# A change to a kernel

A Trainium2 kernel in raw Bass. Each change is traced through the code before it is run; then its result is given, and at the end why.

## The inputs

From the reference program:

~~~python
D_MODEL = 2048
BATCH = 1
SEQ = 256
DEPTH = 2
DEC_BATCH = 8
DEC_SEQ = 1
PAST_LEN = 2048
PAGE_SIZE = 128
N_A_LAYERS = DEPTH // 2
N_B_LAYERS = DEPTH - N_A_LAYERS
DN_HEAD_DIM = 128
DN_QK_HEADS = D_MODEL // 128
DN_V_HEADS = 2 * DN_QK_HEADS
DN_KEY_DIM = DN_QK_HEADS * DN_HEAD_DIM
DN_VAL_DIM = DN_V_HEADS * DN_HEAD_DIM
DN_CONV_DIM = 2 * DN_KEY_DIM + DN_VAL_DIM
DN_CONV_W = 4
DN_CHUNK = 64
DN_IN_DIM = DN_CONV_DIM + DN_VAL_DIM + 2 * DN_V_HEADS
SWA_HEAD_DIM = 64
SWA_HEADS = D_MODEL // SWA_HEAD_DIM
SWA_KV_HEADS = SWA_HEADS // 8
SWA_GROUP = SWA_HEADS // SWA_KV_HEADS
SWA_Q_DIM = SWA_HEADS * SWA_HEAD_DIM
SWA_KV_DIM = SWA_KV_HEADS * SWA_HEAD_DIM
WINDOW = 128
ATTN_SCALE = SWA_HEAD_DIM ** -0.5
REL_BUCKETS = 32
REL_MAX_DIST = 128
D_FF = -(-8 * D_MODEL // (3 * 256)) * 256
EPS = 1e-6
kernel_name = 'yoco_gated_deltanet_swa_sink_step'
_drawn_inputs = setup_inputs
def setup_inputs(seed: int = 0) -> dict:
    key = jax.random.key(seed)
    ks = jax.random.split(key, 24)
    def nrm(k, shape, scale):
        return jax.random.normal(k, shape, jnp.float32) * scale
    D = D_MODEL
    dt = jnp.exp(jax.random.uniform(ks[11], (N_A_LAYERS, DN_V_HEADS), jnp.float32,
                                    minval=math.log(1e-3), maxval=math.log(1e-1)))
    return {
        'x_prompt': nrm(ks[0], (BATCH, SEQ, D), 1.0),
        'x_sample': nrm(ks[1], (DEC_BATCH, DEC_SEQ, D), 1.0),
        'state_delta': nrm(ks[2], (N_A_LAYERS, DEC_BATCH, DN_V_HEADS, DN_HEAD_DIM, DN_HEAD_DIM), 0.05),
        'state_conv': nrm(ks[3], (N_A_LAYERS, DEC_BATCH, DN_CONV_W - 1, DN_CONV_DIM), 1.0),
        'cache_k_win': nrm(ks[4], (DEC_BATCH, WINDOW, SWA_KV_HEADS, SWA_HEAD_DIM), 1.0),
        'cache_v_win': nrm(ks[5], (DEC_BATCH, WINDOW, SWA_KV_HEADS, SWA_HEAD_DIM), 1.0),
        'norm_mix': 1.0 + nrm(ks[6], (DEPTH, D), 0.05),
        'norm_ffn': 1.0 + nrm(ks[7], (DEPTH, D), 0.05),
        'w_in_a': nrm(ks[8], (N_A_LAYERS, D, DN_IN_DIM), D ** -0.5),
        'conv_w_a': nrm(ks[9], (N_A_LAYERS, DN_CONV_W, DN_CONV_DIM), DN_CONV_W ** -0.5),
        'a_log': jnp.log(jax.random.uniform(ks[10], (N_A_LAYERS, DN_V_HEADS), jnp.float32, minval=1.0, maxval=16.0)),
        'dt_bias': dt + jnp.log(-jnp.expm1(-dt)),
        'gnorm_a': 1.0 + nrm(ks[12], (N_A_LAYERS, DN_HEAD_DIM), 0.05),
        'w_out_a': nrm(ks[13], (N_A_LAYERS, DN_VAL_DIM, D), DN_VAL_DIM ** -0.5),
        'norm_kv': 1.0 + nrm(ks[14], (D,), 0.05),
        'w_kv': nrm(ks[15], (D, 2 * SWA_KV_DIM), D ** -0.5),
        'w_q_b': nrm(ks[16], (N_B_LAYERS, D, SWA_Q_DIM), D ** -0.5),
        'w_o_b': nrm(ks[17], (N_B_LAYERS, SWA_Q_DIM, D), SWA_Q_DIM ** -0.5),
        'sinks': nrm(ks[18], (N_B_LAYERS, SWA_HEADS), 0.5),
        'rel_bias': nrm(ks[19], (REL_BUCKETS, SWA_HEADS), 0.5),
        'w_gate_up': nrm(ks[20], (DEPTH, D, 2 * D_FF), D ** -0.5),
        'w_down': nrm(ks[21], (DEPTH, D_FF, D), D_FF ** -0.5),
        'norm_final': 1.0 + nrm(ks[22], (D,), 0.05),
    }
def setup_inputs(seed=0):
    import zlib
    import numpy as np
    out = dict(_drawn_inputs(seed))
    spreads = {}
    factors = {'sinks': 6.522}
    for name, (base, spread) in spreads.items():
        noise = np.random.default_rng([zlib.crc32(name.encode()), seed]).standard_normal(out[name].shape)
        drawn = base * np.exp(spread * noise) if base else spread * noise
        out[name] = __import__('jax').numpy.asarray(drawn.astype(out[name].dtype))
    for name, factor in factors.items():
        out[name] = (out[name] * factor).astype(out[name].dtype)
    return out
~~~

## The kernel

This version passes the check below. Parts that the changes do not touch are left out, as marked.

~~~python
from contextlib import ExitStack
import concourse.bass as bass
import numpy as np
from concourse import mybir
ALU = mybir.AluOpType
ACT = mybir.ActivationFunctionType
AX = mybir.AxisListType
F32 = mybir.dt.float32
F32R = mybir.dt.float32r
ds = bass.ds
P = 128
HP = P // 2
QP = P // 4
EPS = 1e-6
CHUNK = 128
RAW = 4
ELEMS = 1024
# ... lines 18 to 36 stand in the diff
    c = np.concatenate([c, h], axis=1)
    dist = 2 * WINDOW - 1 - np.arange(3 * WINDOW)
    exact = BUCKETS // 2
    far = exact + (np.log(np.maximum(dist, exact).astype(np.float32) / exact)
                   / np.log(np.float32(WINDOW / exact)) * (BUCKETS - exact)).astype(np.int32)
    bucket = np.where(dist < exact, dist, np.minimum(far, BUCKETS - 1))
# ... lines 43 to 49 stand in the diff
              w_gate_up, w_down, norm_final, masks_in, buckets_in,
              y_prompt, y_sample, delta_p, conv_p, kwin_p, vwin_p, delta_s, conv_s, kwin_s, vwin_s):
    D = x_prompt.shape[2]
    NP = x_prompt.shape[1]
    NB = x_sample.shape[0]
    T = NP + NB
    KT = D // P
    VH = state_delta.shape[2]
# ... lines 58 to 63 left out
    HD = cache_k.shape[3]
# ... lines 65 to 96 left out
    with ctx:
        def sb(name, shape, dt=F32, stack=ctx):
            return stack.enter_context(nc.sbuf_tensor(name, shape, dt))
        def sem(name):
            return ctx.enter_context(nc.semaphore(name))
        lower = [ctx.enter_context(nc.psum_tensor(f"bank{i}", [P, 512], F32)) for i in range(4)]
        upper = ctx.enter_context(nc.psum_tensor("upper", [P, 4, 512], F32))
        bank = lower + [upper[:, i, :] for i in range(4)]
        B = bank[4:]
# ... lines 106 to 116 stand in the diff
        h_lo = sb("h_lo", [P, KT, T], F32R)
        w_raw = sb("w_raw", [P, RAW, ELEMS])
        w_hi = sb("w_hi", [P, SPL, ELEMS], F32R)
        w_lo = sb("w_lo", [P, SPL, ELEMS], F32R)
        rstd = sb("rstd", [P, T])
        norm_sq = sb("norm_sq", [P, 2, T])
        norm_h = sb("norm_h", [P, 2, T])
        dl = ExitStack()
        with dl:
# ... lines 126 to 133 left out
            tab_eb = sd("tab_eb", [P, VH, 3])
            gc_rows = sd("gc_rows", [VH, NP])
            setup = ExitStack()
            with setup:
# ... lines 138 to 140 left out
                ba = su("ba", [VH, 8, T])
# ... lines 142 to 144 left out
                gb_pad = su("gb_pad", [VH, 2, P])
# ... lines 146 to 158 left out
            with tail:
                def st_(name, shape, dt=F32):
                    return sb(name, shape, dt, tail)
# ... lines 162 to 165 left out
                qk = st_("qk", [P, 2, T])
# ... lines 167 to 174 left out
                Pa = st_("Pa", [P, 4, HP])
# ... lines 176 to 181 left out
                Xm = st_("Xm", [P, 4, HP])
# ... lines 183 to 186 left out
                S1 = st_("S1", [P, 2, P])
                S2 = st_("S2", [P, 2, P])
# ... lines 189 to 203 stand in the diff
                sc_b = st_("sc_b", [P, 4])
                sc_n = st_("sc_n", [P, 2])
                sc_e = st_("sc_e", [P, 4])
                sc_eg = st_("sc_eg", [P, 2, NB])
# ... lines 208 to 214 stand in the diff
            a_hi = sb("a_hi", [P, FT, T], F32R, low)
            a_lo = sb("a_lo", [P, FT, T], F32R, low)
            x_res = sb("x_res", [P, KT, T], F32, low)
            f_pair = sb("f_pair", [P, 4, T], F32, low)
            f_gate, f_h = f_pair[:, 0:2, :], f_pair[:, 2:4, :]
            f_sq = sb("f_sq", [P, 4, T], F32, low)
            part = sb("part", [P, 4, T], F32, low)
# ... lines 222 to 284 left out
        ba_dve = sem("ba_dve")
        tables_done = sem("tables_done")
# ... lines 287 to 323 left out
        qn_ready = sem("qn_ready")
        v_turned = sem("v_turned")
# ... lines 326 to 332 stand in the diff
        et_pre = sem("et_pre")
        et_exp = sem("et_exp")
# ... lines 335 to 343 left out
        seq_pe = sem("seq_pe")
        seq_act = sem("seq_act")
        seq_dve = sem("seq_dve")
        qdec_ready = sem("qdec_ready")
        prompt_state_stored = sem("prompt_state_stored")
        dec_padded = sem("dec_padded")
        dec_pe = sem("dec_pe")
        dec_act = sem("dec_act")
        dec_dve = sem("dec_dve")
        s_loaded = sem("decode_state_landed")
        s_stored = sem("decode_state_stored")
        outer_pe = sem("outer_pe")
        outer_dve = sem("outer_dve")
# ... lines 357 to 416 left out
        def bc(ap, dim, n):
            shape = list(ap.shape)
            return ap.unsqueeze(dim).broadcast_to(shape[:dim] + [n] + shape[dim:])
# ... lines 420 to 431 left out
        def tiles(pe, c, tl, part=None, cut=6, ends=None, own=False):
# ... lines 433 to 493 left out
        def root_act(act, k, bk=0):
            if k:
                nc.scalar.preload_act_table_set("natural_log_exp_and_others")
            nc.scalar.activation(rstd[:, :], bank[bk][:, 0:T], ACT.Ln, bias=bias_c[:, 0:1],
                                 scale=1.0 / D).then_inc(norm_ln, 1)
# ... lines 499 to 799 left out
        def pe_after_delta(pe):
# ... lines 801 to 1014 left out
            def turn_pair(i):
                for b in range(NBLK):
                    for t in range(2):
                        at = (2 * b + t) * P
# ... lines 1019 to 1078 left out
        def _(sp):
# ... lines 1080 to 1180 left out
            def bias_rows_in(g):
                after(sp, p_add, 8 * (g - 1))
                rows = bias_tiles[4 * g:4 * g + 4, :, :]
                src = bass.AP(rows.tensor, rows.offset + WINDOW - 1,
                              [[3 * WINDOW - 1, P], [P * 3 * WINDOW, 4], [1, 2 * WINDOW]])
                sp.dma_start(bias[:, g % 2, :, :], src).then_inc(bias_in, 16)
# ... lines 1187 to 1206 left out
        def _(pool):
            pool.memset(bias_c[:, 0:1], EPS).then_inc(consts_set, 1)
            pool.memset(bias_c[:, 1:2], EPS * EPS * P).then_inc(consts_set, 1)
            pool.memset(gb_pad[:, :, :], 0.0).then_inc(consts_set, 1)
            pool.dma_start(buckets[:, :], buckets_in).then_inc(at_in, 16)
# ... lines 1212 to 1218 stand in the diff
            pool.wait_ge(at_brow, 1)
            pool.dma_start(bias_rows, brow[:, :]).then_inc(at_bst, 16)
            def cached_rows(g):
                after(pool, silu_done, 2 * g)
                after(pool, dec_padded, 5 * g)
                pool.tensor_copy(cacc[:, :, NP:T], prevconv[:, ds(g, 1), :, :]).then_inc(pool_prev, 1)
            def stage(G):
                after(pool, outer_dve, 16 * G)
                pool.tensor_copy(sc_n[:, :], tab_neg[:, ds(2 * G, 2)]).then_inc(staged, 1)
                pool.tensor_copy(sc_eg[:, :, :], row_eg[:, ds(2 * G, 2), :]).then_inc(staged, 1)
                pool.tensor_copy(sc_eb[:, :, :], tab_eb[:, ds(2 * G, 2), :]).then_inc(staged, 1)
# ... lines 1230 to 1238 left out
            def first_inverse(G):
                pool.wait_ge(inv_dve, 15 * G + 1)
                pool.tensor_tensor(Um[:, 0:2, :], bc(ident_h, 1, 2), PaT[:, 0:2, :], ALU.subtract).then_inc(um_ready, 1)
                for b in range(2):
                    at, to = slice(HP * b, HP * (b + 1)), slice(HP * (1 - b), HP * (2 - b))
                    pool.wait_ge(um_ready, 3 * G + (1 + b))
                    pool.tensor_tensor(Um[to, 2:4, :], bc(ident_h[at, :], 1, 2), PaT[at, 2:4, :], ALU.subtract
                                       ).then_inc(um_ready, 1)
# ... lines 1247 to 1265 stand in the diff
                pool.wait_ge(ba_act, 7)
                pool.dma_start(gc_dram, gc_rows[:, :]).then_inc(gc_out, 16)
                pool.wait_ge(gc_out, 16)
# ... lines 1269 to 1275 stand in the diff
            def turn(g, G):
                for j in range(12):
                    if G is not None:
                        if j == 0:
                            stage(G)
                        elif j == 1:
# ... lines 1282 to 1289 stand in the diff
                            stage_gate(g)
                        elif j == 10:
# ... lines 1292 to 1299 left out
        def _(act):
            act.dma_start(ident, masks_in[:, 0:P]).then_inc(ident_in, 16)
# ... lines 1302 to 1314 left out
            for t in range(KT):
                act.wait_ge(x_turned, t + 2)
                nc.scalar.activation(x_first[:, t, 0:NP], bank[t % 4][:, 0:NP], ACT.Copy).then_inc(x_copied, 1)
# ... lines 1318 to 1331 left out
            nc.scalar.activation(ones_r[:, :], ones, ACT.Copy).then_inc(aux_copied, 1)
# ... lines 1333 to 1352 left out
            def write_gates(n):
# ... lines 1354 to 1367 left out
                elif n == 3:
# ... lines 1369 to 1374 left out
                    nc.scalar.activation(tab_neg[:, :], bank[7][:, VH:2 * VH], ACT.Exp).then_inc(ba_act, 1)
                else:
                    act.wait_ge(ba_pe, 4)
                    nc.scalar.activation(row_eg[:, :, :], bank[6][:, 0:VH * NB], ACT.Exp).then_inc(ba_act, 1)
                    at = VH * NB
                    nc.scalar.activation(tab_eb[:, :, 0], bank[6][:, at:at + VH], ACT.Exp).then_inc(ba_act, 1)
                    nc.scalar.activation(tab_eb[:, :, 1], bank[6][:, at + VH:at + 2 * VH], ACT.Copy).then_inc(ba_act, 1)
            def unit_copy(g, u, odd):
                first = isinstance(g, int) and g == 0 and u == 0
                act.wait_ge(w_used, 5 if first else 12 * g + (C_IN + 4 * (u + 1)))
# ... lines 1385 to 1406 left out
                for t in (2 * u, 2 * u + 1):
                    nc.scalar.activation(cacc[:, t, 0:NP], craw[:, t, 0:NP], ACT.Copy,
                                         scale=convw[:, ds(g, 1), t, 0]).then_inc(conv_tap, 1)
            def silu_qk(g, G):
                act.wait_ge(conv_out, 2 * g + 1)
                if G is not None:
# ... lines 1413 to 1419 stand in the diff
                after(act, qn_ready, g)
                nc.scalar.activation(k_sq[:, :], qk[:, 1, :], ACT.Square).then_inc(sq_ready, 1)
# ... lines 1422 to 1428 stand in the diff
                act.wait_ge(unit_copied, 3 * G + 3)
                nc.scalar.activation(zs[:, :, :], zs[:, :, :], ACT.Silu).then_inc(z_done, 1)
            def silu_v(g):
                act.wait_ge(conv_out, 2 * g + 2)
                nc.scalar.activation(vv, vv, ACT.Silu).then_inc(silu_done, 1)
                nc.scalar.preload_act_table_set("natural_log_exp_and_others")
            def early(g, n):
# ... lines 1436 to 1442 left out
                elif n == 22:
# ... lines 1444 to 1446 left out
                    nc.scalar.activation(k_sq[:, :], k_sq[:, :], ACT.Exp, scale=-0.5).then_inc(rn_ready, 1)
# ... lines 1448 to 1450 left out
            def step(G, n):
# ... lines 1452 to 1463 left out
                elif n == 5:
                    act.wait_ge(inv_pe, 12 * G + 2)
                    nc.scalar.activation(twos(Pa), pair23, ACT.Copy).then_inc(inv_act, 1)
# ... lines 1467 to 1471 left out
                elif n == 7:
                    act.wait_ge(inv_pe, 12 * G + 6)
                    nc.scalar.activation(twos(Um), pair23, ACT.Copy).then_inc(inv_act, 1)
                    for b in range(2):
                        at, to = slice(HP * b, HP * (b + 1)), slice(HP * (1 - b), HP * (2 - b))
                        m = nc.scalar.activation(Us[to, :, :], pair23[at, 1, :].rearrange("p (m n) -> p m n", m=2), ACT.Copy)
                    m.then_inc(inv_act, 1)
                elif n == 12:
                    act.wait_ge(inv_pe, 12 * G + 9)
                    for b in range(2):
                        at = slice(HP * b, HP * (b + 1))
                        m = nc.scalar.activation(UF[at, :, at], Um[at, :, :], ACT.Copy)
                    m.then_inc(inv_act, 1)
                elif n == 13:
                    act.wait_ge(inv_dve, 15 * G + 13)
                    nc.scalar.activation(Um[0:HP, 0:2, :], UF[HP:P, 0:2, HP:P], ACT.Copy).then_inc(inv_act, 1)
                    after(act, on_added, G)
                    nc.scalar.activation(q_sq[:, :], qk[:, 0, :], ACT.Square, scale=float(P * EPS ** 0.5)).then_inc(q_sq_ready, 1)
                elif n == 14:
                    act.wait_ge(inv_pe, 12 * G + 12)
                    for b in range(2):
                        m = nc.scalar.activation(UF[0:HP, 2 * b:2 * b + 2, HP:P],
                                                 B[0][HP * b:HP * (b + 1), 0:P].rearrange("p (m n) -> p m n", m=2),
                                                 ACT.Copy, scale=-1.0)
                    m.then_inc(inv_act, 1)
# ... lines 1497 to 1511 stand in the diff
                    act.wait_ge(on_ss, G + 1)
                    for i in range(2):
                        nc.scalar.activation(sqn[:, i, :], B[i][:, 0:T], ACT.Ln, bias=bias_c[:, 1:2],
                                             scale=1.0 / P).then_inc(on_ln, 1)
                    act.wait_ge(on_ln, 2 * G + 2)
                    nc.scalar.activation(sqn[:, :, :], sqn[:, :, :], ACT.Exp, scale=-0.5).then_inc(on_rn, 1)
# ... lines 1518 to 1586 left out
        def _(pe):
# ... lines 1588 to 1621 left out
            def write_gates(n):
                if n == 0:
                    pe.wait_ge(ba_dve, 7)
                    pe.wait_ge(prev_copied, 3)
                    for q_, src in ((0, 6), (1, 1)):
                        for c in range(2):
                            at = (2 * q_ + c) * VH
                            m = nc.tensor.transpose(bank[4][:, at:at + VH], ba[:, src, c * P:(c + 1) * P], ident[0:VH, 0:VH])
                    m.then_inc(ba_pe, 1)
                elif n == 1:
# ... lines 1632 to 1637 left out
                    nc.tensor.matmul(bank[7][:, 0:2 * VH], incl, tok_gb[:, 0, :, :], start=True, stop=True).then_inc(ba_pe, 1)
                else:
                    pe.wait_ge(ba_dve, 10)
                    nc.tensor.matmul(bank[6][:, 0:VH * NB], ones[0:VH, :], dexp[:, :, :], start=True, stop=True)
                    for q_ in range(2):
                        at = VH * NB + q_ * VH
# ... lines 1644 to 1647 left out
            def quarter(b, half_):
                at = HP * b + QP * half_
                return slice(at, at + QP)
            def each4(out, lhsT, rhs_):
                for i in range(2):
                    for b in range(2):
                        for m_ in (i, i + 2):
                            to = block(b if m_ < 2 else 1 - b)
                            mm = nc.tensor.matmul(out[to, m_ // 2, i * HP:(i + 1) * HP], lhsT(m_, b), rhs_(m_, b),
                                                  start=True, stop=True)
                return mm
            def half(t):
# ... lines 1660 to 1670 stand in the diff
                    pe.wait_ge(qn_ready, G + 1)
                    after(pe, outer_dve, 16 * G - 4)
                    for c in range(2):
                        m = nc.tensor.matmul(B[2][:, c * 2 * P:(c + 1) * 2 * P], qk[:, 1, c * P:(c + 1) * P],
                                             qk[:, :, c * P:(c + 1) * P], start=True, stop=True)
# ... lines 1676 to 1678 left out
                    for h in range(2):
                        for c in range(2):
                            at = (2 * h + c) * P
# ... lines 1682 to 1690 left out
                elif n == 4:
# ... lines 1692 to 1694 left out
                    each4(pair01, half(PaT), half(Pa)).then_inc(inv_pe, 1)
# ... lines 1696 to 1703 left out
                elif n == 6:
                    inv(inv_act, 2)
                    inv(inv_dve, 5)
                    each4(pair23, half(PaT), half(Pa)).then_inc(inv_pe, 1)
# ... lines 1708 to 1722 left out
                elif n == 11:
                    inv(inv_dve, 11)
                    for m_ in range(4):
                        for b in range(2):
                            lo, up = quarter(b, 1), quarter(b, 0)
# ... lines 1728 to 1730 left out
                elif n == 12:
                    inv(inv_dve, 12)
                    for m_ in range(4):
                        for b in range(2):
                            lo, up = quarter(b, 1), quarter(b, 0)
# ... lines 1736 to 1738 left out
                elif n == 13:
                    inv(inv_act, 7)
                    inv(inv_dve, 14)
                    for i in range(2):
                        for b in range(2):
                            m_ = 2 * b + i
# ... lines 1745 to 1747 left out
                elif n == 14:
                    inv(inv_act, 8)
                    inv(inv_dve, 15)
                    for i in range(2):
                        for b in range(2):
                            known = UF[block(1), 2 + i, block(1)] if b else Um[block(0), i, :]
                            m = nc.tensor.matmul(B[0][block(b), i * HP:(i + 1) * HP], Xm[block(b), i, :], known,
                                                 start=True, stop=True)
                    m.then_inc(inv_pe, 1)
                elif n == 15:
                    inv(inv_act, 9)
                    for h in range(2):
                        m = nc.tensor.matmul(B[1][:, h * P:(h + 1) * P], UF[:, 2 * h, :], vtok[:, h, 0, :],
# ... lines 1761 to 1769 stand in the diff
                    for h in range(2):
                        m = nc.tensor.matmul(B[2][:, h * NP:h * NP + P], vn[:, h, :], intraT[:, 2 * h, :],
                                             start=True, stop=True)
                    m.then_inc(seq_pe, 1)
                    pe.wait_ge(seq_dve, 7 * G + 2)
                    pe.wait_ge(k_copied, G + 1)
                    nc.tensor.matmul(B[3][:, 0:2 * P], ktok[:, 0, :], vn2[:, :, :], start=True,
# ... lines 1777 to 1790 stand in the diff
                elif n == 18:
                    pe.wait_ge(seq_dve, 7 * G + 4)
                    for h in range(2):
# ... lines 1794 to 1801 stand in the diff
                    for h in range(2):
                        out = B[2][:, h * NP + P:(h + 1) * NP]
                        nc.tensor.matmul(out, S1[:, h, :], qdec[:, h, :], start=True, stop=False)
                        m = nc.tensor.matmul(out, vn[:, h, :], intraT[:, 2 * h + 1, :], start=False, stop=True)
                    m.then_inc(seq_pe, 1)
# ... lines 1807 to 1830 stand in the diff
                    for i in range(2):
                        m = nc.tensor.matmul(B[i][:, 0:T], ones, sqn[:, i, :], start=True, stop=True)
                    m.then_inc(on_ss, 1)
            def early(g, G):
                pe.wait_ge(sq_ready, 3 * g + 3)
# ... lines 1836 to 1843 stand in the diff
            def turn(g, G):
                for j in range(12):
# ... lines 1846 to 1899 left out
        def _(dve):
            tt, ts, stt = nc.vector.tensor_tensor, nc.vector.tensor_scalar, nc.vector.scalar_tensor_tensor
# ... lines 1902 to 1930 left out
            def conv_state(n):
# ... lines 1932 to 1935 left out
                else:
# ... lines 1937 to 1939 left out
                    nc.vector.tensor_reduce(prevconv[:, :, 2:4, :], pc[:, 2 * KT:CT, :, :].rearrange(
                        "p (g t) b r -> p g t b r", t=2), AX.X, ALU.add).then_inc(prev_dve, 2)
            def write_gates(n):
                if n == 0:
                    dve.wait_ge(ba_act, 1)
                    ts(ba[:, 3, :], ba[:, 0, :], 1.0, None, ALU.add).then_inc(ba_dve, 1)
                    dve.wait_ge(ba_dve, 1)
                    nc.vector.reciprocal(ba[:, 1, :], ba[:, 3, :]).then_inc(ba_dve, 1)
                    dve.wait_ge(ba_act, 3)
                    ts(ba[:, 2, :], ba[:, 2, :], hcol[:, 1:2], None, ALU.add).then_inc(ba_dve, 1)
                    dve.wait_ge(ba_dve, 3)
                    ts(ba[:, 7, :], ba[:, 2, :], 0.0, None, ALU.max).then_inc(ba_dve, 1)
                    dve.wait_ge(ba_dve, 4)
                    stt(ba[:, 4, :], ba[:, 7, :], -2.0, ba[:, 2, :], ALU.mult, ALU.add).then_inc(ba_dve, 1)
                elif n == 1:
                    dve.wait_ge(ba_act, 5)
                    tt(ba[:, 0, :], ba[:, 7, :], ba[:, 5, :], ALU.add).then_inc(ba_dve, 1)
                    dve.wait_ge(ba_dve, 6)
                    ts(ba[:, 6, :], ba[:, 0, :], hcol[:, 2:3], -1.0, ALU.mult, ALU.mult).then_inc(ba_dve, 1)
                    dve.wait_ge(ba_dve, 7)
                    eye = ident[0:VH, 0:VH].unsqueeze(2).broadcast_to([VH, VH, NB])
# ... lines 1961 to 1972 stand in the diff
                    dve.wait_ge(conv_tap, 4 * g + (2 * u + k - 1))
# ... lines 1974 to 1977 left out
                n = T if j == 3 else NP
                stt(cacc[:, t, 0:n], craw[:, t, j:j + n], convw[:, ds(g, 1), t, j], cacc[:, t, 0:n], ALU.mult, ALU.add
                    ).then_inc(conv_out if k == 7 else conv_step, 1)
            def early(g, n):
                if 10 <= n < 14:
                    m_ = n - 10
# ... lines 1984 to 1997 left out
                elif n == 19:
                    dve.wait_ge(sq_ready, 3 * g + 2)
                    tt(k_hl[:, 1, :], k_sq[:, :], k_hl[:, 0, :].bitcast(F32), ALU.subtract).then_inc(sq_ready, 1)
                elif n == 22:
                    dve.wait_ge(rn_ready, g + 1)
                    tt(qk[:, 1, :], qk[:, 1, :], k_sq[:, :], ALU.mult).then_inc(qn_ready, 1)
# ... lines 2004 to 2019 left out
            def step(G, n):
# ... lines 2021 to 2023 left out
                h2 = lambda ap: ap.rearrange("p (h n) -> p h n", h=2)
# ... lines 2025 to 2042 left out
                elif 4 <= n <= 13 and n != 9:
# ... lines 2044 to 2059 left out
                    elif n == 6:
                        got(4)
                        tt(a2(Pb[:, :, :]), b2(pair23), m22(ident_h), ALU.add).then_inc(inv_dve, 1)
# ... lines 2063 to 2068 left out
                    elif n == 10:
                        got(8)
                        tt(twos(Um), twos(Um), pair01, ALU.subtract).then_inc(inv_dve, 1)
# ... lines 2072 to 2076 left out
                    elif n == 12:
                        got(10)
                        dve.wait_ge(inv_act, 9 * G + 7)
                        for b in range(2):
                            at = HP * b
# ... lines 2082 to 2084 left out
                        nc.vector.transpose(Tm[QP:HP, :, 0:QP], UF[0:QP, :, QP:HP]).then_inc(inv_dve, 1)
# ... lines 2086 to 2089 left out
                elif n in (15, 18):
# ... lines 2091 to 2093 left out
                    col = lambda s: s[:, c::2].unsqueeze(2).broadcast_to([P, 2, P])
                    tt(vn[:, :, :], h2(B[1 - c][:, 0:2 * P]), col(sc_b), ALU.mult).then_inc(seq_dve, 1)
# ... lines 2096 to 2129 stand in the diff
                        m = stt(S2[:, h, :], S1[:, h, :], egR[:, h, P - 1:P], B[3][:, h * P:(h + 1) * P],
# ... lines 2131 to 2143 stand in the diff
                        dve.wait_ge(q_sq_ready, G + 1)
                        tt(sqn[:, :, :], sqn[:, :, :], bc(q_sq[:, :], 1, 2), ALU.add).then_inc(on_added, 1)
# ... lines 2146 to 2428 left out
    masks, buckets = shape_constants()
# ... lines 2430 to 2445 left out
~~~

## The check

Each version is built for the chip and then run in the instruction-level simulator with its race detector on. The run must end, and the outputs must be finite and agree with the reference within bounds. A version can fail by a data race, a semaphore race, a deadlock, NaN or inf, wrong values, a read of memory that it has not written, or a refusal by the build. The simulator fills memory that was never written with NaN and refuses most reads of bytes that still belong to an earlier tile.

## Change 1, to the kernel above

~~~diff
--- before.py
+++ after.py
@@ -18,19 +18,17 @@
 WINDOW = 128
 BUCKETS = 32
 MASKED = -1e30
-NCONST = 5
+NCONST = 4
 NHALF = 4
 SEL = 8
+NSEL = 2 * SEL + 8
 def shape_constants():
     i = np.arange(P)
     row, col = i[:, None], i[None, :]
     up = row < col
     same = lambda m: row // m == col // m
     level = lambda m: same(2 * m) & ~same(m) & up
-    tile, b = row // 32, row % 8
-    here = (b % 4 == tile) & (row % 32 < 16)
-    gather = here & np.where(row % 32 < 8, (col < 96) & (col % 32 == b), col == 96 + b)
-    blocks = [row == col, row <= col, up, row >= 0, gather]
+    blocks = [row == col, row <= col, up, row >= 0]
     c = np.concatenate([b.astype(np.float32) * np.ones((P, P), np.float32) for b in blocks], axis=1)
     halves = [row == col, up & same(16), level(16).T, level(32)]
     h = np.concatenate([np.concatenate([b[0:64, 0:64], b[64:P, 64:P]]).astype(np.float32) for b in halves], axis=1)
@@ -43,7 +41,14 @@
     valid = (dist >= 0) & (dist < WINDOW)
     onehot = ((bucket[None, :] == np.arange(BUCKETS)[:, None]) & valid).astype(np.float32)
     floor = np.where(valid, 0.0, MASKED).astype(np.float32)[None, :] * np.ones((BUCKETS, 1), np.float32)
-    c = np.concatenate([c, (row % 32 == np.arange(SEL)[None, :]).astype(np.float32)], axis=1)
+    y = row % 32
+    part, r = np.where(y < SEL, y // 2, -1), y % 2
+    token = row // 32 + 4 * r == np.arange(SEL)[None, :]
+    first = [np.where(r == k, (part == 0) * 1.0 - (part == 1) + (part == 2), 0.0) for k in range(2)]
+    rest = [1.0 * ((r == k) & (part == 1)) for k in range(2)]
+    c = np.concatenate([c, token & (part == 0), token & (part == 3), *first, *rest,
+                        1.0 * ((part == 0) | (part == 1)) - (part == 2), part == 2, part == 3, part != 3
+                        ], axis=1).astype(np.float32)
     return np.ascontiguousarray(c), np.ascontiguousarray(np.concatenate([onehot, floor], axis=1))
 def yoco_step(nc, x_prompt, x_sample, state_delta, state_conv, cache_k, cache_v, norm_mix, norm_ffn,
               w_in, conv_w, a_log, dt_bias, gnorm, w_out, norm_kv, w_kv, w_q, w_o, sinks, rel_bias,
@@ -106,11 +111,14 @@
         pair01, pair23 = upper[:, 0:2, 0:P], upper[:, 2:4, 0:P]
         def twos(t):
             return t[:, :, :].rearrange("p (a m) n -> p a (m n)", a=2)
-        masks = sb("masks", [P, NCONST * P + NHALF * HP + SEL])
-        ident, incl, strict, ones, gather = (masks[:, i * P:(i + 1) * P] for i in range(NCONST))
+        masks = sb("masks", [P, NCONST * P + NHALF * HP + NSEL])
+        ident, incl, strict, ones = (masks[:, i * P:(i + 1) * P] for i in range(NCONST))
         ident_h, base_h, lvl16_h, lvl32_h = (
             masks[:, NCONST * P + i * HP:NCONST * P + (i + 1) * HP] for i in range(NHALF))
-        sel8 = masks[:, NCONST * P + NHALF * HP:NCONST * P + NHALF * HP + NB]
+        sel = masks[:, NCONST * P + NHALF * HP:]
+        key_sel, query_sel = sel[:, 0:NB], sel[:, NB:2 * NB]
+        k_first, k_rest = ([sel[:, 2 * NB + 2 * i + r:2 * NB + 2 * i + r + 1] for r in range(2)] for i in range(2))
+        d_first, d_rest, is_query, not_query = (sel[:, 2 * NB + 4 + i:2 * NB + 5 + i] for i in range(4))
         gains = sb("gains", [P, 6 * KT + 1])
         bias_c = sb("bias_c", [P, 2])
         h_hi = sb("h_hi", [P, KT, T], F32R)
@@ -189,15 +197,14 @@
                 s_dec = st_("s_dec", [P, 2, NB, P])
                 strow = st_("strow", [4 * (3 + NB), P])
                 crow = st_("crow", [P, 4, 3 + NB])
-                kmask = st_("kmask", [96, NB, P], F32R)
-                dec_dr = st_("dec_dr", [96, 2, P], F32R)
-                kq_diag = st_("kq_diag", [P, NB * 33])
-                kq_rows = st_("kq_rows", [P, 2, P])
+                kmask = st_("kmask", [P, 2, P], F32R)
+                dec_dr = st_("dec_dr", [P, 2, P], F32R)
+                kq_diag = st_("kq_diag", [P, 2 * (P + 1)])
                 q_sq = st_("q_sq", [P, T])
                 ones_r = st_("ones_r", [P, P], F32R)
                 floor = st_("floor", [P, P])
                 k_hl = st_("k_hl", [P, 2, T], F32R)
-                kv_pad = st_("kv_pad", [P, 3, 96])
+                kv_pad = st_("kv_pad", [P, 3, P])
                 dec_qk = st_("dec_qk", [P, NB])
                 dec_sel = st_("dec_sel", [P, 2, NB])
                 sc_g = st_("sc_g", [P, 4])
@@ -208,7 +215,6 @@
                 sc_eb = st_("sc_eb", [P, 2, 3])
                 sqn, oT, rhs, UF, Fm = norm_sq, norm_h, vn, NT, Xm
                 vv = cacc[:, 2:4, :]
-                dec_kd = Pa[0:96, 0:2, :].rearrange("p a n -> p (a n)").bitcast(F32R)
                 dec_d = Pb[:, :, :].rearrange("p (h a) n -> p h (a n)", h=2)
         low = ExitStack()
         with low:
@@ -326,7 +332,6 @@
         v_copied = sem("v_copied")
         k_turned = sem("k_turned")
         k_copied = sem("k_copied")
-        kmask_ready = sem("kmask_ready")
         gc_out = sem("gc_out")
         gc_landed = sem("gc_landed")
         gc_first = sem("gc_first")
@@ -1212,7 +1217,7 @@
             pool.dma_start(relb[:, :], rel_bias).then_inc(at_in, 16)
             pool.wait_ge(x_copied, KT + 1)
             pool.memset(craw[:, :, 0:3], 0.0).then_inc(pads_set, 1)
-            for t in (kq_diag[:, :], kv_pad[:, :, :], dec_qk[:, :]):
+            for t in (kq_diag[:, :], kv_pad[:, :, :]):
                 pool.memset(t, 0.0).then_inc(pads_set, 1)
             pool.wait_ge(norm_lo, KT // 2)
             pool.dma_start(x_spill, x_first[:, :, :].rearrange("p t n -> p (t n)")).then_inc(x_spilled, 16)
@@ -1247,19 +1252,17 @@
                 pool.wait_ge(um_ready, 3 * G + 3)
             def decode_pads(G):
                 pool.wait_ge(qn_ready, G + 1)
-                diag = kq_diag[:, :].rearrange("p (b c) -> p b c", c=33)
-                thrice = kv_pad[:, :, :].rearrange("p m (g c) -> p m g c", c=32)[:, :, :, 0:NB]
+                diag = kq_diag[:, :].rearrange("p (r x) -> p r x", r=2)[:, :, 0:P].rearrange("p r (c y) -> p r c y", c=4)
+                thrice = lambda m: kv_pad[:, m, :].rearrange("p (c y) -> p c y", c=4)[:, :, 0:6].rearrange(
+                    "p c (k r) -> p c k r", r=2)
+                rc = lambda t: t.rearrange("p (r c) -> p r c", r=2)
+                three = lambda t: t.rearrange("p (r c) -> p c r", r=2).unsqueeze(2).broadcast_to([P, 4, 3, 2])
                 k, q = qk[:, 1, NP:T], qk[:, 0, NP:T]
-                pool.tensor_tensor(diag[:, :, 0], k, ones[:, 0:NB], ALU.mult).then_inc(dec_padded, 1)
-                pool.tensor_copy(diag[:, :, NB], q).then_inc(dec_padded, 1)
-                pool.tensor_copy(thrice[:, 0, :, :], bc(k, 1, 3)).then_inc(dec_padded, 1)
+                pool.tensor_copy(diag[:, :, :, 0:6:2], rc(k).unsqueeze(3).broadcast_to([P, 2, 4, 3])).then_inc(dec_padded, 1)
+                pool.tensor_copy(diag[:, :, :, 6], rc(q)).then_inc(dec_padded, 1)
+                pool.tensor_copy(thrice(0), three(k)).then_inc(dec_padded, 1)
                 for h in range(2):
-                    pool.tensor_copy(thrice[:, 1 + h, :, :], bc(vv[:, h, NP:T], 1, 3)).then_inc(dec_padded, 1)
-            def decode_keys(G):
-                pool.wait_ge(dec_dve, 11 * G + 2)
-                pool.tensor_tensor(kmask[:, :, :], bc(dec_kd.bitcast(F32), 1, NB),
-                                   sel8[0:96, :].unsqueeze(2).broadcast_to([96, NB, P]),
-                                   ALU.mult).then_inc(kmask_ready, 1)
+                    pool.tensor_copy(thrice(1 + h), three(vv[:, h, NP:T])).then_inc(dec_padded, 1)
             def first_turn():
                 pool.wait_ge(prev_dve, 4)
                 cached_rows(0)
@@ -1269,7 +1272,7 @@
                 pool.dma_start(gcb[:, :, :], gc_dram[0:2, :].unsqueeze(0).broadcast_to([P, 2, NP])).then_inc(gc_first, 16)
                 pool.wait_ge(x_spilled, 16)
                 pool.wait_ge(at_bst, 16)
-                pool.wait_ge(tables_done, 2)
+                pool.wait_ge(tables_done, 3)
                 stage_gate(0)
                 strict_beta(0)
                 pool.dma_start(conv_s[0, :, 0:2, :], state_conv[0, :, 1:3, :]).then_inc(stored, 16)
@@ -1282,8 +1285,6 @@
                             first_inverse(G)
                         elif j == 2:
                             decode_pads(G)
-                        elif j == 8:
-                            decode_keys(G)
                     if g is not None:
                         if j == 3:
                             cached_rows(g)
@@ -1413,7 +1414,7 @@
                     act.wait_ge(seq_pe, 7 * G + 4)
                     act.wait_ge(qdec_ready, G + 1)
                     act.wait_ge(dec_padded, 5 * G + 5)
-                    act.wait_ge(dec_pe, 4 * G + 1)
+                    act.wait_ge(dec_pe, 3 * G + 1)
                 nc.scalar.activation(qk[:, :, :], cacc[:, 0:2, :], ACT.Silu).then_inc(silu_done, 1)
             def square_qk(g):
                 act.wait_ge(silu_done, 2 * g + 1)
@@ -1422,7 +1423,7 @@
                 act.wait_ge(sq_ready, 3 * g + 1)
                 nc.scalar.activation(k_hl[:, 0, :], k_sq[:, :], ACT.Copy).then_inc(sq_ready, 1)
             def decode_out(G):
-                act.wait_ge(dec_pe, 4 * G + 4)
+                act.wait_ge(dec_pe, 3 * G + 3)
                 nc.scalar.activation(oT[:, :, NP:T], B[1][:, 0:2 * NB].rearrange("p (h b) -> p h b", h=2),
                                      ACT.Copy).then_inc(dec_act, 1)
             def silu_z(G):
@@ -1497,15 +1498,20 @@
                 elif n == 16:
                     act.wait_ge(seq_pe, 7 * G + 3)
                     nc.scalar.activation(S1[:, :, :], B[3][:, 0:2 * P], ACT.Copy).then_inc(seq_act, 1)
+                elif n == 17:
+                    act.wait_ge(dec_pe, 3 * G + 1)
+                    for r in range(2):
+                        m = nc.scalar.activation(kmask[:, r, :], B[0][:, 2 * P:3 * P], ACT.Copy, scale=k_first[r])
+                    m.then_inc(dec_act, 1)
                 elif n == 19:
-                    act.wait_ge(dec_dve, 11 * G + 7)
-                    nc.scalar.activation(dec_dr[:, :, :], dec_d[0:96, :, :], ACT.Copy).then_inc(dec_act, 1)
+                    act.wait_ge(dec_dve, 8 * G + 6)
+                    nc.scalar.activation(dec_dr[:, :, :], dec_d, ACT.Copy, scale=d_first).then_inc(dec_act, 1)
                     act.wait_ge(seq_pe, 7 * G + 6)
                     nc.scalar.activation(oT[:, :, 0:NP], B[2][:, :].rearrange("p (h n) -> p h n", h=2),
                                          ACT.Copy).then_inc(seq_act, 1)
                 elif n == 20:
                     act.wait_ge(seq_act, 2 * G + 2)
-                    act.wait_ge(dec_act, 2 * G + 2)
+                    act.wait_ge(dec_act, 3 * G + 3)
                     after(act, on_scaled, G)
                     nc.scalar.activation(sqn[:, :, :], oT[:, :, :], ACT.Square).then_inc(on_sq, 1)
                 elif n == 23:
@@ -1660,11 +1666,6 @@
                 return lambda m_, b: t[block(b), m_, :]
             def full(t):
                 return lambda m_, b: t[block(b), m_, block(b)]
-            def outer(i):
-                for bb in range(2):
-                    mm = nc.tensor.matmul(B[2 + i % 2][:, bb * 2 * P:(bb + 1) * 2 * P], kmask[:, 2 * i + bb, :],
-                                          dec_dr[:, :, :], start=True, stop=True)
-                return mm
             def step(G, n):
                 inv = lambda s, k: pe.wait_ge(s, (9 if s is inv_act else 15) * G + k)
                 if n == 1:
@@ -1761,9 +1762,9 @@
                                              start=True, stop=True)
                     m.then_inc(seq_pe, 1)
                     pe.wait_ge(dec_padded, 5 * G + 5)
-                    for i in range(3):
-                        nc.tensor.transpose(B[0][0:96, i * P:(i + 1) * P], kv_pad[:, i, :], ident)
-                    nc.tensor.matmul(B[0][0:96, 3 * P:3 * P + NB], kv_pad[:, 0, :], qk[:, 0, NP:T], start=True,
+                    for i, m_ in enumerate((1, 2, 0)):
+                        nc.tensor.transpose(B[0][:, i * P:(i + 1) * P], kv_pad[:, m_, :], ident)
+                    nc.tensor.matmul(B[0][:, 3 * P:3 * P + NB], kv_pad[:, 0, :], qk[:, 0, NP:T], start=True,
                                      stop=True).then_inc(dec_pe, 1)
                 elif n == 16:
                     pe.wait_ge(seq_dve, 7 * G + 1)
@@ -1777,14 +1778,14 @@
                                      stop=True).then_inc(seq_pe, 1)
                 elif n == 17:
                     pe.wait_ge(seq_act, 2 * G + 1)
-                    pe.wait_ge(dec_dve, 11 * G + 4)
+                    pe.wait_ge(dec_dve, 8 * G + 1)
                     nc.tensor.matmul(B[0][:, 0:2 * P], qk[:, 1, P:2 * P], S1[:, :, :], start=True,
                                      stop=True).then_inc(seq_pe, 1)
                     pe.wait_ge(s_loaded, 32 * G + 32)
                     for r in range(2):
                         for c in range(4):
-                            b = 4 * r + c
-                            m = nc.tensor.matmul(B[1][32 * c:32 * c + 32, 0:2 * P], kq_diag[:, 32 * b:32 * b + 32],
+                            b, at = 4 * r + c, P * r + 32 * c
+                            m = nc.tensor.matmul(B[1][32 * c:32 * c + 32, 0:2 * P], kq_diag[:, at:at + 32],
                                                  s_dec[:, :, b, :], start=(r == 0), stop=(r == 1),
                                                  tile_position=(0, 32 * c))
                     m.then_inc(dec_pe, 1)
@@ -1794,8 +1795,6 @@
                         m = nc.tensor.matmul(B[0][:, h * P:(h + 1) * P], UF[:, 2 * h + 1, :], rhs[:, h, :],
                                              start=True, stop=True)
                     m.then_inc(seq_pe, 1)
-                    pe.wait_ge(dec_dve, 11 * G + 5)
-                    nc.tensor.matmul(B[1][:, 0:2 * P], gather, kq_rows[:, :, :], start=True, stop=True).then_inc(dec_pe, 1)
                 elif n == 19:
                     pe.wait_ge(seq_dve, 7 * G + 5)
                     pe.wait_ge(qdec_ready, G + 1)
@@ -1807,24 +1806,25 @@
                     pe.wait_ge(seq_dve, 7 * G + 6)
                     nc.tensor.matmul(B[3][:, 0:2 * P], ktok[:, 1, :], vn2[:, :, :], start=True,
                                      stop=True).then_inc(seq_pe, 1)
-                    pe.wait_ge(dec_dve, 11 * G + 10)
+                    pe.wait_ge(dec_dve, 8 * G + 6)
                     for h in range(2):
                         m = nc.tensor.matmul(B[1][:, h * NB:(h + 1) * NB], dec_d[:, h, :], dec_sel[:, h, :],
                                              start=True, stop=True)
                     m.then_inc(dec_pe, 1)
                 elif n == 21:
-                    pe.wait_ge(kmask_ready, G + 1)
-                    pe.wait_ge(dec_dve, 11 * G + 11)
+                    pe.wait_ge(dec_dve, 8 * G + 8)
                     pe.wait_ge(seq_act, 2 * G + 2)
-                    outer(0).then_inc(outer_pe, 1)
+                    pe.wait_ge(dec_act, 3 * G + 3)
                     pe.wait_ge(seq_dve, 7 * G + 7)
-                    outer(1).then_inc(outer_pe, 1)
-                elif n == 22:
-                    pe.wait_ge(outer_dve, 16 * G + 4)
-                    outer(2).then_inc(outer_pe, 1)
+                    for r in range(2):
+                        for c in range(4):
+                            at = slice(32 * c, 32 * c + 32)
+                            m = nc.tensor.matmul(B[c][:, r * 2 * P:(r + 1) * 2 * P], kmask[at, r, :], dec_dr[at, :, :],
+                                                 start=True, stop=True, tile_position=(32 * c, 0))
+                            if r:
+                                m.then_inc(outer_pe, 1)
                 elif n == 23:
                     pe.wait_ge(outer_dve, 16 * G + 8)
-                    outer(3).then_inc(outer_pe, 1)
                     pe.wait_ge(on_sq, G + 1)
                     pe.wait_ge(rn_ln, min(G + 1, GROUPS - 1) + 1)
                     pe.wait_ge(on_added, G + 1)
@@ -1836,8 +1836,7 @@
                 if G is None:
                     pe.wait_ge(aux_copied, 3)
                 if G is not None:
-                    pe.wait_ge(dec_act, 2 * G + 2)
-                    pe.wait_ge(seq_dve, 7 * G + 5)
+                    pe.wait_ge(outer_dve, 16 * G + 4)
                 nc.tensor.matmul(B[0][:, 0:T], ones_r[:, :], k_hl[:, 0, :], start=True, stop=False)
                 nc.tensor.matmul(B[0][:, 0:T], ones_r[:, :], k_hl[:, 1, :], start=False, stop=True
                                  ).then_inc(ss_ready, 1)
@@ -1961,12 +1960,15 @@
                     tt(dexp[:, :, :], bc(ba[:, 6, NP:T], 1, VH), eye, ALU.mult).then_inc(ba_dve, 1)
                     dve.wait_ge(consts_set, 3)
                     for q_, src in ((0, 6), (1, 1)):
-                        nc.vector.tensor_copy(gb_pad[:, q_, :].rearrange("p (g c) -> p g c", c=32)[:, :, 0:NB],
-                                              bc(ba[:, src, NP:T], 1, 4)).then_inc(ba_dve, 1)
+                        nc.vector.tensor_copy(gb_pad[:, q_, :].rearrange("p (c y) -> p c y", c=4)[:, :, 0:NB].rearrange(
+                            "p c (k r) -> p c k r", r=2), ba[:, src, NP:T].rearrange("p (r c) -> p c r", r=2).unsqueeze(
+                            2).broadcast_to([VH, 4, 4, 2])).then_inc(ba_dve, 1)
                 else:
                     dve.wait_ge(ba_act, 13)
                     ts(tab_neg[:, :], tab_neg[:, :], -1.0, None, ALU.mult).then_inc(tables_done, 1)
                     stt(tab_eb[:, :, 2], tab_eb[:, :, 0], -1.0, tab_eb[:, :, 1], ALU.mult, ALU.mult).then_inc(tables_done, 1)
+                    dve.wait_ge(tables_done, 2)
+                    ts(tab_eb[:, :, 2], tab_eb[:, :, 2], not_query, is_query, ALU.mult, ALU.add).then_inc(tables_done, 1)
             def conv(g, u, k):
                 j, t = k // 2, 2 * u + k % 2
                 if j == 1:
@@ -2096,34 +2098,33 @@
                     dve.wait_ge(seq_dve, 7 * G + k)
                     tt(vn2[:, :, :], vn[:, :, :], col(sc_e), ALU.mult).then_inc(seq_dve, 1)
                     if n == 18:
-                        dve.wait_ge(dec_pe, 4 * G + 3)
-                        dve.wait_ge(dec_dve, 11 * G + 4)
-                        for h in range(2):
-                            stt(dec_d[0:96, h, :], B[1][0:96, h * P:(h + 1) * P], sc_eb[0:96, h, 2:3], dec_d[0:96, h, :],
-                                ALU.mult, ALU.add).then_inc(dec_dve, 1)
-                        nc.vector.tensor_copy(dec_d[96:P, :, :], h2(B[1][96:P, 0:2 * P])).then_inc(dec_dve, 1)
-                        for h in range(2):
-                            stt(dec_sel[:, h, :], ident[:, 96:96 + NB], sc_eb[:, h, 0:1], dec_qk[:, :], ALU.mult,
-                                ALU.add).then_inc(dec_dve, 1)
+                        dve.wait_ge(dec_act, 3 * G + 1)
+                        for r in range(2):
+                            m = stt(kmask[:, r, :], B[0][:, 2 * P:3 * P], k_rest[r], kmask[:, r, :].bitcast(F32),
+                                    ALU.mult, ALU.add)
+                        m.then_inc(dec_dve, 1)
                 elif n == 16:
-                    dve.wait_ge(dec_pe, 4 * G + 1)
-                    nc.vector.tensor_copy(dec_kd, B[0][0:96, 0:P]).then_inc(dec_dve, 1)
-                    dve.wait_ge(dec_dve, 11 * G + 1)
-                    tt(dec_kd[64:96], B[0][64:96, 0:P], dec_kd[64:96].bitcast(F32), ALU.subtract).then_inc(dec_dve, 1)
-                    tt(dec_d[0:96, :, :], h2(B[0][0:96, P:3 * P]), sc_eb[0:96, :, 1].unsqueeze(2).broadcast_to([96, 2, P]),
+                    dve.wait_ge(dec_pe, 3 * G + 1)
+                    tt(dec_d, h2(B[0][:, 0:2 * P]), sc_eb[:, :, 1].unsqueeze(2).broadcast_to([P, 2, P]),
                        ALU.mult).then_inc(dec_dve, 1)
-                    tt(dec_qk[0:96, :], B[0][0:96, 3 * P:3 * P + NB], ident[0:96, 0:NB], ALU.mult).then_inc(dec_dve, 1)
+                    tt(dec_qk[:, :], B[0][:, 3 * P:3 * P + NB], key_sel, ALU.mult).then_inc(dec_dve, 1)
                 elif n == 17:
                     dve.wait_ge(seq_pe, 7 * G + 4)
                     for h in range(2):
                         stt(rhs[:, h, :], B[0][:, h * P:(h + 1) * P], sc_n[:, h:h + 1], vtok[:, h, 1, :],
                             ALU.mult, ALU.add).then_inc(seq_dve, 1)
-                    dve.wait_ge(dec_pe, 4 * G + 2)
-                    nc.vector.tensor_copy(kq_rows[:, :, :], h2(B[1][:, 0:2 * P])).then_inc(dec_dve, 1)
+                    dve.wait_ge(dec_dve, 8 * G + 2)
+                    for h in range(2):
+                        stt(dec_sel[:, h, :], query_sel, sc_eb[:, h, 0:1], dec_qk[:, :], ALU.mult, ALU.add
+                            ).then_inc(dec_dve, 1)
+                    dve.wait_ge(dec_pe, 3 * G + 2)
+                    for h in range(2):
+                        stt(dec_d[:, h, :], B[1][:, h * P:(h + 1) * P], sc_eb[:, h, 2:3], dec_d[:, h, :],
+                            ALU.mult, ALU.add).then_inc(dec_dve, 1)
                 elif n == 19:
-                    dve.wait_ge(dec_act, 2 * G + 1)
-                    mid = dec_dr[32:64]
-                    tt(mid, dec_d[32:64, :, :], mid.bitcast(F32), ALU.subtract).then_inc(dec_dve, 1)
+                    dve.wait_ge(dec_act, 3 * G + 2)
+                    stt(dec_dr[:, :, :], dec_d, d_rest, dec_dr[:, :, :].bitcast(F32), ALU.mult, ALU.add
+                        ).then_inc(dec_dve, 1)
                     dve.wait_ge(seq_pe, 7 * G + 7)
                     after(dve, prompt_state_stored, 16 * G)
                     for h in range(2):
@@ -2131,13 +2132,12 @@
                                 ALU.mult, ALU.add)
                     m.then_inc(seq_dve, 1)
                 elif n in (21, 22, 23):
-                    for i in ((0, 1), (2,), (3,))[n - 21]:
-                        dve.wait_ge(outer_pe, 4 * G + (i + 1))
-                        for bb in range(2):
+                    for c in ((0, 1), (2,), (3,))[n - 21]:
+                        dve.wait_ge(outer_pe, 4 * G + (c + 1))
+                        for r in range(2):
                             for h in range(2):
-                                s = s_dec[:, h, 2 * i + bb, :]
-                                at = (2 * bb + h) * P
-                                stt(s, s, sc_eg[:, h, 2 * i + bb:2 * i + bb + 1], B[2 + i % 2][:, at:at + P],
+                                b, at = 4 * r + c, (2 * r + h) * P
+                                stt(s_dec[:, h, b, :], s_dec[:, h, b, :], sc_eg[:, h, b:b + 1], B[c][:, at:at + P],
                                     ALU.mult, ALU.add).then_inc(outer_dve, 1)
                     if n == 21:
                         dve.wait_ge(on_sq, G + 1)
~~~

### Trace

1. Hunks in order.
- Constants: `gather` leaves, `NCONST` 4, `NSEL` 24 new selector columns (`key_sel`, `query_sel`, `k_first`, `k_rest`, `d_first`, `d_rest`, `is_query`, `not_query`).
- Tiles: `kmask` [P,2,P], `dec_dr` [P,2,P], `kq_diag` [P,258], `kv_pad` [P,3,P]; `kq_rows`, `dec_kd`, `kmask_ready` go.
- Pool: the `dec_qk` memset leaves `pads_set`; `decode_pads` gets new layouts; `decode_keys` goes; `tables_done` wait 2→3.
- ACT: `dec_pe` stride 4→3; new n==17 writes `kmask` from `B[0][:, 2P:3P]`; n==19 scales by `d_first`; `dec_act` stride 3.
- PE: n==15 transposes into B[0] on 128 partitions; n==17 reads `kq_diag` at `P*r+32c`; the gather matmul goes; n==21 issues eight row-tiled matmuls into B[0..3]; n==22 goes; `early` waits `outer_dve 16G+4`.
- DVE: `gb_pad` layout, third `tables_done`, `dec_dve` stride 8, new `kmask` update at n==18, n==21..23 read B[c].

2. Counts per group. `dec_pe`: n15, n17, n19 = 3. `dec_act`: n17 (1), n19 (2), `decode_out` (3). `dec_dve`: n16 gives 1, 2; n17 gives 3, 4 (`dec_sel`), 5, 6 (`dec_d`); n18 gives 7; n19 gives 8. `outer_pe`: four, at r=1, c=0..3. `outer_dve`: 4×2×2 = 16. Every new wait constant matches these. `pads_set` drops from 4 to 3 increments; its waiter is left out and is not in the diff. The total could strand a wait for 4, but the printed lines do not show the value.

3. Contents of B[0] after PE n==15: columns 0:P and P:2P hold v (`m_` 1, 2), 2P:3P holds k (`m_` 0), 3P:3P+8 holds k·q. In the old code k sat in 0:P and only DVE read the bank, at n==16.

4. Readers after `dec_pe 3G+1`. DVE n==16: `dve.wait_ge(dec_pe, 3 * G + 1)`, then reads `B[0][:, 0:2P]` and `B[0][:, 3P:3P+NB]`. ACT n==17: `act.wait_ge(dec_pe, 3 * G + 1)`, then two reads of `B[0][:, 2 * P:3 * P]`. Both cover all 128 partitions, so all four quadrants. Is ACT ordered against DVE? Just before, ACT n==16 waits `seq_pe 7G+3`, the B[3] matmul, which waits `seq_dve 7G+2`, the last n==15 DVE increment. For G=0, that orders ACT after DVE's `vn2` write, but not after DVE's n==16 reads, which raise only `dec_dve` 1 and 2. ACT n==17 holds no `dec_dve` wait. The Trainium skill, "PSUM — Partial Sum Buffer", states that two different engines on one bank and quadrant at once collide, read against read and disjoint columns included. This pair is unordered.

5. PE n==17 writes `B[0][:, 0:2 * P]` after `seq_act 2G+1` and `dec_dve 8G+1`. For G=0: `seq_act` 1 is ACT's n==16 copy into S1, and in `step` ACT's very next instructions are the n==17 reads of B[0], whose wait on `dec_pe` 1 was met long before. So PE's write to B[0] columns 0:256 and ACT's reads of B[0] columns 256:384 both follow one event, the S1 copy. PE has no `dec_act 3G+1` wait here; ACT has no `seq_pe 7G+4` wait before n==17 on the printed lines. A TensorE write and a ScalarE read share a bank and quadrants with nothing between them. The same holds for G=1 (`seq_act` 3) and every later group.

6. The same PE write against DVE. The old wait was `dec_dve 11G+4`, the last n==16 read of B[0]. The new wait `8G+1` covers only the `dec_d` read. The `dec_qk` read of `B[0][:, 3P:3P+NB]` raises 2, which PE does not await. The bytes differ (0:256 against 384:392), the bank is the same: a second unordered TensorE/VectorE pair.

7. DVE n==17 reads `B[0][:, h*P:(h+1)*P]` after `seq_pe 7G+4`, with no `dec_act` wait, so it may overlap ACT's n==17 reads too. DVE n==18 waits `dec_act 3G+1` before reading `B[0][:, 2P:3P]` and `kmask`, which orders it behind ACT. PE n==18's write to B[0] 0:2P raises `seq_pe 7G+5`; DVE's wait ahead of its n==18 `vn` read is in lines left out.

8. PE n==21. It waits `dec_dve 8G+8` (covers `kmask` at 7 and `dec_dr` at 8), `seq_act 2G+2` (ACT's read of B[2]), `dec_act 3G+3` (`decode_out` read of B[1]), `seq_dve 7G+7` (DVE's read of B[3]). Row tile c writes only B[c], so no two row tiles share a bank. DVE reads B[c] after `outer_pe 4G+c+1`, raised by the r=1 matmul; matmuls complete in program order by the Trainium skill, "TensorE: Matmul & The Clock Gate", so r=0 is covered. `early` writes B[0] after `outer_dve 16G+4`, the four c=0 reads; n==23 writes B[0], B[1] after `16G+8`; n==1 of the next group writes B[2] after `16G-4`, which is 12 of the previous group, c=2 done. These close. Whether `decode_out` precedes the `rn` steps in ACT's order is in left-out lines.

9. First writes. `dec_qk` is now written on all 128 partitions at n==16 before `dec_sel` reads it (`dec_dve 8G+2`). `dec_d` is written whole at n==16. `kv_pad` and `kq_diag` are zeroed by memset, [P,3,128] and [P,258]. `diag` r=1 starts at 129: token (1,c) lands at 129+32c+{0,2,4,6}, read at 128+32c, so local odd columns 1,3,5,7, matching `r = y % 2`. The largest read is 128+96+32 = 256 ≤ 258. `gb_pad` y = 2k+r, k=0..3, matches `part = y // 2`.

10. Values. `kmask`: ACT writes ±round(k); DVE adds `k_rest`·k for part 1, giving k − hi. `dec_dr`: part 2 gets −hi, then +d. Pairs: hi·hi, lo·hi, hi·lo, as before. Part 3 rows have zero v in `kv_pad`, so `dec_d` there is 1×(q·S) through `is_query`. `dec_sel` takes `query_sel`·eg plus `key_sel`·(k·q) on part 0. The algebra agrees. `tab_eb[:, :, 2]` is rewritten after `tables_done 2`, and Pool waits 3.

11. Legality. Each DVE instruction has at most one PSUM tensor input; the pointer scalars are fp32 [P,1]; F32R operands start at partitions 32c with `tile_position=(32c, 0)`. The Trainium skill does not say whether float32r accepts a 32-row tile, so a refusal stays a small possibility. SBUF shrinks, mostly through `kmask` (4 KiB → 1 KiB per partition).

12. Weighing. The values and counts close. The fault shown on the printed lines is bank B[0] in group 0: ACT's n==17 reads against PE's n==17 write, both behind the S1 copy (step 5), with the DVE/ACT and PE/DVE pairs of steps 4, 6, 7 beside it. It stands on every schedule as a missing order. A stranded `pads_set` wait rests on unseen lines and a build refusal on what the skill does not say; both rank lower. The forecast is a PSUM bank conflict reported as a data race.

Verdict before the run: it fails with a data race (chance of passing: 24 in 100).

### Result

The version failed with a data race.

~~~text
PsumBankConflict: PSUM bank conflict (core 0): PE WRITE(upper) and the earlier DVE READ(upper) both use PSUM bank 4, partitions 0-31, and nothing orders them: the earlier instruction is DVE instruction #131 and engine PE is only synchronized with DVE instructions through #130.
Prior Instruction I-25426 : DVE TensorTensor out=[dt.float32@dec_qk_set:[[8, 128], [1, 8]]] in=[dt.float32@upper_set+384:[[2048, 128], [1, 8]], dt.float32@masks_set+768:[[792, 128], [1, 8]]] op=AluOpType.mult  update:S[dec_dve]++1
Current Instruction I-7158 :  PE Matmult wait:S[dec_dve]>=1 out=[dt.float32@upper_set:[[2048, 128], [1, 256]]] in=[dt.float32@S1_set:[[256, 128], [1, 256]], dt.float32@qk_set+392:[[528, 128], [1, 128]]] start_tensor_calc=True stop_tensor_calc=True tile_size=(128, 128) tile_position=(0, 0)  update:S[seq_pe]++1
~~~

## Trying a fix

Step 6 found it: the PE write to bank 4, `B[0]`, waits `dec_dve` 1, while DVE #131, the `dec_qk` read, raises 2. Steps 4, 5 and 7 name the unordered ACT reads; placing them before DVE's reads and PE's next write mends those too.

~~~diff
--- before.py
+++ after.py
@@ -1497,11 +1497,10 @@
                     m.then_inc(inv_act, 1)
                 elif n == 16:
-                    act.wait_ge(seq_pe, 7 * G + 3)
-                    nc.scalar.activation(S1[:, :, :], B[3][:, 0:2 * P], ACT.Copy).then_inc(seq_act, 1)
-                elif n == 17:
                     act.wait_ge(dec_pe, 3 * G + 1)
                     for r in range(2):
                         m = nc.scalar.activation(kmask[:, r, :], B[0][:, 2 * P:3 * P], ACT.Copy, scale=k_first[r])
                     m.then_inc(dec_act, 1)
+                    act.wait_ge(seq_pe, 7 * G + 3)
+                    nc.scalar.activation(S1[:, :, :], B[3][:, 0:2 * P], ACT.Copy).then_inc(seq_act, 1)
                 elif n == 19:
                     act.wait_ge(dec_dve, 8 * G + 6)
@@ -1779,5 +1778,5 @@
                 elif n == 17:
                     pe.wait_ge(seq_act, 2 * G + 1)
-                    pe.wait_ge(dec_dve, 8 * G + 1)
+                    pe.wait_ge(dec_dve, 8 * G + 2)
                     nc.tensor.matmul(B[0][:, 0:2 * P], qk[:, 1, P:2 * P], S1[:, :, :], start=True,
                                      stop=True).then_inc(seq_pe, 1)
@@ -2106,4 +2105,5 @@
                 elif n == 16:
                     dve.wait_ge(dec_pe, 3 * G + 1)
+                    dve.wait_ge(dec_act, 3 * G + 1)
                     tt(dec_d, h2(B[0][:, 0:2 * P]), sc_eb[:, :, 1].unsqueeze(2).broadcast_to([P, 2, P]),
                        ALU.mult).then_inc(dec_dve, 1)
~~~

After PE n==15, ACT reads `B[0]`, raises `dec_act` 3G+1, DVE then reads and raises `dec_dve` 8G+2, and only then does PE write. All counts per group stay. ACT's moved reads need only PE n==15, so no cycle shows on printed lines. The left-out turn order, the `pads_set` waiter and a hidden conflict around `early` remain the risks; passing is the likelier outcome. Chance of passing: 77 in 100.

The patched version passed the check.

The patched version passed, which confirms the three edits together but none alone; it was not run on a chip. It cures the fault: PE's write now follows both DVE reads and, through `dec_dve`, ACT's two reads. It rules out the overlap of ACT's `kmask` copies with DVE's n==16 reads, which the bank rule forbids, and puts those copies ahead of the `S1` copy. DVE n==18's wait for `dec_act` 3G+1 is now redundant.

## Why change 1 failed

The rule comes from the Trainium skill, "PSUM — Partial Sum Buffer": two engines must not access one bank and quadrant at once, even at disjoint columns. In the original kernel `pe.wait_ge(dec_dve, 11 * G + 4)` covered all four n==16 increments, the last raised by the `dec_qk` read.

A chip is harmed when the two accesses overlap in time: the skill page gives `PSUM_COLLISION`, status 1004 and mostly wrong reads. This kernel on a chip is not run.

The trace in hindsight. Step 6 named the reported pair exactly: "The new wait `8G+1` covers only the `dec_d` read". Step 12 ranked it below step 5's ACT/PE pair, which the message does not name; whether that pair would be reported alone was not run. Step 3's "only DVE read the bank, at n==16" is false as worded: ACT read `B[0]` at n==14 and DVE again at n==17; it holds only between PE's n==15 and n==17 writes. Step 5's "very next instructions" rested on left-out ACT ordering. Step 2's "Every new wait constant matches these" is false for one constant: the strides are right, but PE's `8 * G + 1` is one short of the second n==16 read. Step 11's doubt is settled for this check: the build accepted the float32r row tiles. Step 2's doubt about a stranded `pads_set` wait is settled too: the patched version leaves those lines as they were and ran to its end. Step 10's values are supported in the simulator only.

To carry over. When a semaphore's per-group count is renumbered, check that the waits guarding a matmul into a PSUM bank still order it after the last earlier read or write by another engine in that bank and the quadrants the matmul writes, not just after the accesses to the same columns.
